# A change to a kernel

A Trainium2 kernel in raw Bass. Each change is traced through the code before it is run; then its result is given, and at the end why.

## The inputs

From the reference program:

~~~python
D_MODEL = 1024
BATCH = 1
SEQ = 256
DEPTH = 2
POOL_WINDOWS = (2, 4, 8, 16)
POOL_GROUP = 128
POOL_WIDTH = POOL_GROUP * len(POOL_WINDOWS)
ATTN_HEADS = 8
HEAD_DIM = 64
ATTN_WIDTH = ATTN_HEADS * HEAD_DIM
MOBA_BLOCK = 256
MOBA_TOPK = 3
Q_CHUNK = 64
RNN_BLOCKS = 10
RNN_BLOCK = 128
RNN_WIDTH = RNN_BLOCKS * RNN_BLOCK
RNN_CONV = 4
RG_C = 8.0
D_FF = 2816
FFN_CONV = 3
EPS = 1e-6
NEG_INF = -1e30
N_EVEN = (DEPTH + 1) // 2
N_ODD = DEPTH // 2
DEPTH_2 = 1
N_BRANCH = 4
D_MIX = D_MODEL // N_BRANCH
HEAD_A = 64
H_A = D_MIX // HEAD_A
LORA_W = 32
LORA_A = 32
LORA_V = 32
LORA_G = 64
LNX_EPS = 64e-5
CHUNK = 128
GROUP_B = 64
G_B = D_MIX // GROUP_B
CONV_K = 3
GROUP_D = 16
G_D = D_MIX // GROUP_D
N_STATE = 64
D_FF_2 = 4 * D_MODEL
LN_EPS = 1e-5
A_COLS = 3 * D_MIX + LORA_W + LORA_A + LORA_G
B_COLS = 2 * D_MIX
C_COLS = 3 * D_MIX
D_COLS = D_MIX
GATE_COLS = N_BRANCH * D_MODEL
OFF_B = A_COLS
OFF_C = OFF_B + B_COLS
OFF_D = OFF_C + C_COLS
OFF_G = OFF_D + D_COLS
def setup_inputs(seed=0):
    out = dict(first_inputs(seed))
    for name, value in second_inputs(seed + 1).items():
        if name != "x":
            out[name + "_2"] = value
    return out
def setup_inputs(seed=0):
    import zlib
    import numpy as np
    out = dict(_drawn_inputs(seed))
    spreads = {}
    factors = {'pa_q_gain': 5.107,
     'pa_k_gain': 5.546,
     'rg_conv_b': 2.992,
     'rg_b_a': 64.0,
     'rg_b_x': 47.717,
     'ffn_conv_b': 5.204,
     'rwkv_w2_2': 8.0,
     'rwkv_a0_2': 8.0,
     'rwkv_a2_2': 4.32,
     'rwkv_kk_2': 26.56,
     'rwkv_ka_2': 6.289,
     'rwkv_rk_2': 3.112,
     'rwkv_lnx_w_2': 8.0,
     'rwkv_lnx_b_2': 64.0,
     'sg_ln_w_2': 8.0,
     'sg_ln_b_2': 64.0,
     'sg_bs_2': 7.443,
     's5_a_re_2': 64.0,
     's5_a_im_2': 64.0,
     's5_b_re_2': 64.0,
     's5_b_im_2': 64.0,
     's5_c_re_2': 64.0,
     's5_c_im_2': 64.0,
     's5_log_dt_2': 64.0}
    for name, (base, spread) in spreads.items():
        noise = np.random.default_rng([zlib.crc32(name.encode()), seed]).standard_normal(out[name].shape)
        drawn = base * np.exp(spread * noise) if base else spread * noise
        out[name] = __import__('jax').numpy.asarray(drawn.astype(out[name].dtype))
    for name, factor in factors.items():
        out[name] = (out[name] * factor).astype(out[name].dtype)
    return out
~~~

## The kernel

This version passes the check below. Parts that the changes do not touch are left out, as marked.

~~~python
from contextlib import ExitStack
import concourse.bass as bass
import numpy as np
from concourse import mybir
F32 = mybir.dt.float32
F32R = mybir.dt.float32r
ALU = mybir.AluOpType
ACT = mybir.ActivationFunctionType
AX = mybir.AxisListType.X
MUL, ADD, SUB, MAX, MIN = ALU.mult, ALU.add, ALU.subtract, ALU.max, ALU.min
T = 256
TWO_PI = 6.283185307179586
# ... lines 13 to 61 left out
    st = np.zeros((128, 4, 8))
# ... lines 63 to 73 left out
EARLY = [
# ... lines 75 to 119 left out
    for at in PLAN:
# ... lines 121 to 139 left out
NR, NS, AHEAD = 6, 5, 3
class Signal:
# ... lines 142 to 144 left out
        self.sem, self.n, self.at = sem, 0, {}
    def up(self, key, by=1):
        self.n += by
        self.at[key] = self.n
        return self.sem, by
    def alias(self, key):
        self.at[key] = self.n
    def wait_ge(self, e, key=None):
        if not Signal.dry:
            v, k = self.n if key is None else self.at[key], (id(e), id(self))
            if Signal.passed.get(k, 0) < v:
                Signal.passed[k] = v
                e.wait_ge(self.sem, v)
class Blank:
    def then_inc(self, *_):
        return self
# ... lines 161 to 163 left out
    tensor_copy = reciprocal = memset = tensor_reduce = tensor_tensor_scan = dma_start = wait_ge = none
def build(nc, d, out):
    with ExitStack() as ctx:
        cnt = [0]
        def alloc(stack, name, shape, dt=F32):
            cnt[0] += 1
            return stack.enter_context(nc.sbuf_tensor(f"{name}_{cnt[0]}", shape, dt))
# ... lines 171 to 181 left out
        whi = [alloc(ctx, f"whi{i}", [128, 8, 128], F32R) for i in range(NS)]
        wlo = [alloc(ctx, f"wlo{i}", [128, 8, 128], F32R) for i in range(NS)]
# ... lines 184 to 191 left out
        mod = alloc(ctx, "mod", [128, 48])
        gsc = alloc(ctx, "gsc", [128, 2, 8])
# ... lines 194 to 202 stand in the diff
        sq = alloc(st, "sq", [128, 4, T])
        rq = alloc(st, "rq", [128, 2, T])
# ... lines 205 to 217 left out
        st.close()
        st = ExitStack()
        hidh = [alloc(st, "hidh", [128, 22, T], F32R)] * 2
        hidl = [alloc(st, "hidl", [128, 22, T], F32R)] * 2
# ... lines 222 to 229 stand in the diff
        rr = alloc(st, "rr", [128, 10, T])
        ii = alloc(st, "ii", [128, 10, T])
        yh = alloc(st, "yh", [128, 10, T], F32R)
# ... lines 233 to 239 stand in the diff
        hidl[1] = alloc(st, "hidl", [128, 22, T], F32R)
# ... lines 241 to 246 stand in the diff
        yin = alloc(st, "yin", [128, 8, T])
        lora = alloc(st, "lora", [128, 256])
        kr, bks, ve, al_ = (alloc(st, n, [128, 4, T]) for n in ("kr", "bks", "ve", "aald"))
        At, Rt, bn_, cs = (alloc(st, n, [128, 2, T]) for n in ("at", "rt", "bn", "cs"))
        lo_ = alloc(st, "lo", [128, T])
        omu, mid, en = (alloc(st, n, [128, 8]) for n in ("omu", "mid", "en"))
        s2 = ExitStack()
# ... lines 254 to 258 left out
        s2.close()
        s2 = ExitStack()
# ... lines 261 to 272 left out
        s2.close()
        st.close()
        st = ExitStack()
# ... lines 276 to 278 left out
        st.close()
# ... lines 280 to 303 left out
        cfr = [cf[:, n, :] for n in range(8)]
# ... lines 305 to 319 left out
        gslot, turns, before, held = {}, 0, {}, [None] * 3
# ... lines 321 to 333 left out
        high, low, through = signal("high"), signal("low"), signal("through")
        square, sum_v, sum_g, stat = signal("square"), signal("sum_dve"), signal("sum_pool"), signal("stat")
        mean, root, scaled, hhigh, hlow = (signal(n) for n in ("mean", "root", "scaled", "hhigh", "hlow"))
        modded, resid, plain, shifted = signal("modded"), signal("resid"), signal("plain"), signal("shifted")
        ada_pe, ada_act, ada_dve = signal("ada_pe"), signal("ada_act"), signal("ada_dve")
        par_act, par_dve = signal("s5par_act"), signal("s5par_dve")
        at_pe, at_act, at_dve = signal("attn_pe"), signal("attn_act"), signal("attn_dve")
        ff_act, ff_dve = signal("ffn_act"), signal("ffn_dve")
        rg_pe, rg_act, rg_dve, rg_pool = signal("rg_pe"), signal("rg_act"), signal("rg_dve"), signal("rg_pool")
# ... lines 343 to 359 left out
        def tensor_program(e):
# ... lines 361 to 363 left out
            def mm(o, l, r, start=True, stop=True):
                return e.matmul(o, l, r, start=start, stop=stop)
# ... lines 366 to 376 left out
            def give(key, s, ev):
                b = where[key]
                held.discard(b)
                freed[b] = s, ev
            def linear(w, ms, of, nk, need):
                outs = [take((w, m))[:, 0:T] for m in ms]
                for parts in zip(*(chunks(w, m, nk) for m in ms)):
                    k, n = parts[0][1:]
                    for q in range(n):
                        need(k + q)
                        rh, rl = of(k + q)
                        for (c, _, _), o in zip(parts, outs):
                            low.wait_ge(e, c)
                            j = turn[c] % NS
                            mm(o, whi[j][:, q, :], rh, k + q == 0, False)
                            mm(o, whi[j][:, q, :], rl, False, False)
                            t = mm(o, wlo[j][:, q, :], rh, False, k + q == nk - 1)
                            if q == n - 1:
                                t.then_inc(*through.up(c))
            def project(w, ms, n):
                linear(w, ms, lambda k: (hh[:, k, 0:T], hl[:, k, 0:T]), 8, lambda k: hlow.wait_ge(e, (n, "scaled", k)))
            def early(n):
                c = width(n)
                outs = [take(at)[:, 0:c] for at in EARLY[n]]
                for k in range(8):
                    hlow.wait_ge(e, (n, k))
                    for (w, m), o in zip(EARLY[n], outs):
                        at = tail(w, m)
                        low.wait_ge(e, at)
                        j = turn[at] % NS
                        mm(o, whi[j][:, k, :], hh[:, k, 0:c], k == 0, False)
                        mm(o, whi[j][:, k, :], hl[:, k, 0:c], False, False)
                        t = mm(o, wlo[j][:, k, :], hh[:, k, 0:c], False, k == 7)
                        if k == 7:
                            t.then_inc(*through.up(at))
                    if k < 7:
                        t.then_inc(*plain.up((n, k)))
                    if k == 1:
# ... lines 415 to 421 stand in the diff
                give(("stat", n), mean, n)
            def residual(n, w, nk, of, need, also=None):
                for ms in ([0, 1], [2], [3], [4], [5], [6], [7]) if nk == 8 else [[m] for m in range(8)]:
                    linear(w, ms, of, nk, need)
                    for m in ms:
                        give((w, m), resid, (n, m))
# ... lines 428 to 430 left out
            def mod_step():
# ... lines 432 to 437 left out
                for z in range(2):
# ... lines 439 to 444 left out
                    t.then_inc(*through.up(c))
# ... lines 446 to 537 left out
            def conv_ffn(l):
                w = f"ffn_w_in{l}"
                n = 2 * l + 1
                early(n)
                for i, at in enumerate(EARLY[n]):
                    give(at, ff_dve, (l, "lift", i))
                project(w, [23, 2], n)
                give((w, 23), ff_dve, (l, "g", 1))
                give((w, 2), ff_dve, (l, "u", 2))
                for m in range(2, 22):
                    if m > 2:
                        project(w, [m], n)
                        give((w, m), ff_dve, (l, "u", m))
                    project(w, [m + 22], n)
                    give((w, m + 22), ff_dve, (l, "g", m))
                    if m in ADA_IN[l]:
                        mod_step()
                def also(m):
                    mod_turn()
                residual(2 * l + 2, f"ffn_w_out{l}", 22, pair(hidh[l], hidl[l]), lambda k: ff_dve.wait_ge(e, (l, "lo", k)), also)
            def rglru():
                def ri(m):
                    p, p2 = take(("r", m)), take(("i", m))
                    wab_in.wait_ge(e, "all")
                    rg_dve.wait_ge(e, ("x", m))
                    mm(p[:, 0:T], wab[:, m, :], xr[:, m, :]).then_inc(*rg_pe.up(("r", m)))
                    mm(p2[:, 0:T], wab[:, 10 + m, :], xr[:, m, :]).then_inc(*rg_pe.up(("i", m)))
                    give(("r", m), rg_act, ("r", m))
                    give(("i", m), rg_act, ("i", m))
                early(2)
                for m in range(3):
                    give(("rg_w_in", m + 10), rg_dve, ("lift", m))
                for m in range(3, 10):
                    if m == 3:
                        project("rg_w_in", [13, 14], 2)
                    elif m > 4:
                        project("rg_w_in", [m + 10], 2)
                    give(("rg_w_in", m + 10), rg_dve, ("x", m))
                    for i in RI[m]:
                        ri(i)
                    if m in ADA_RG[0]:
                        mod_step()
                for m in range(10):
                    project("rg_w_in", [m], 2)
                    give(("rg_w_in", m), rg_act, ("gate", m))
                    mod_turn()
                    if m in ADA_RG[1]:
                        mod_step()
# ... lines 586 to 606 stand in the diff
                landed[c % NR].wait_ge(e, c)
                {0: rw_dve, 1: sg_dve, 2: sv_dve, 3: s5_act}[n].wait_ge(e, "y")
# ... lines 609 to 611 left out
                t.then_inc(*through.up(c))
                give(("yw", m, n), mx_dve, ("prod", m, n))
            def mixers():
                def column(m):
                    if m == 0:
                        project("w_in", [0, 1], 4)
                    elif m != 1 and m not in lifted:
# ... lines 619 to 621 left out
                    elif m < 11:
                        give(("w_in", m), sg_act, ("in", m - 7))
                    elif m < 15:
                        give(("w_in", m), sv_act, ("in", m - 11))
                    elif m < 17:
# ... lines 627 to 629 left out
                def merge(m, n):
                    c = 19 + 8 * n + m
                    project("w_in", [c], 4)
                    give(("w_in", c), mx_act, ("gate", m, n))
# ... lines 634 to 830 left out
                steps = {"R": rwkv(), "S": s5(), "G": sg()}
# ... lines 832 to 854 left out
            conv_ffn(0)
            rglru()
            conv_ffn(1)
# ... lines 858 to 861 left out
        def used(e, c):
            if order[c][0] == "rg_w_out" and order[c][2] == 9:
                rg_pe.wait_ge(e, ("out", 7))
            else:
                through.wait_ge(e, c)
        def scalar_program(e):
            split = [0]
            ada = [0]
            def act(o, i, func, scale=1.0, bias=0.0, acc=None):
                return e.activation(o, i, func, bias=bias, scale=scale, accum_out=acc)
            def feed(c):
                while split[0] < min(c + AHEAD + 2, len(order)):
                    n = split[0]
                    split[0] += 1
                    if n in turn:
# ... lines 877 to 880 left out
                        act(whi[j % NS][:, 0:nk, :], ring[n % NR][:, 0:nk, :], ACT.Copy).then_inc(*high.up(n))
            def out_of(w, m, nk=8):
                through.wait_ge(e, tail(w, m, nk))
                return ps[where[w, m]][:, 0:T]
            def gather(n, m):
                if m == 0:
                    if n:
                        stat.wait_ge(e, n - 1)
# ... lines 889 to 899 stand in the diff
                act(rst[:, :], rst[:, :], ACT.Sqrt).then_inc(*root.up(n))
            def high_of_h(n, m):
                last_h = {1: ("pa_w_in", 3), 2: ("ffn_w_in0", 43), 3: ("rg_w_in", 9), 4: ("ffn_w_in1", 43), 5: ("w_in", 26)}
                if n and m == 0:
                    through.wait_ge(e, tail(*last_h[n]))
                    if n > 3:
                        ada_dve.wait_ge(e, "gsc")
                        sh = mod[:, 24 * (n - 4):24 * (n - 4) + 8].unsqueeze(2).to_broadcast([128, 8, 2])
                        act(hh[:, :, T:T + 2], sh, ACT.Copy).then_inc(*hhigh.up((n, "shift")))
                act(hh[:, m, 0:T], x[:, m, :], ACT.Copy, gain(n, m)).then_inc(*hhigh.up((n, m)))
            def h_tiles(n):
                stats(n)
                for k in range(8):
# ... lines 913 to 919 left out
                    else:
                        through.wait_ge(e, tail(*EARLY[n][2]))
                    act(hh[:, k, 0:T], r, ACT.Copy).then_inc(*hhigh.up((n, "scaled", k)))
                    if k in (3, 6):
                        feed(first(n) + k // 3)
            def residual(n, w, nk, also=None):
                for ms in ([0, 1], [2], [3], [4], [5], [6], [7]) if nk == 8 else [[m] for m in range(8)]:
                    feed(tail(w, ms[-1], nk))
                    for m in ms:
                        resid.wait_ge(e, (n, m))
# ... lines 930 to 936 left out
            def mod_step():
# ... lines 938 to 942 left out
                if k == 7:
                    through.wait_ge(e, c)
                    if r:
                        ada_pe.wait_ge(e, r - 1)
                    act(mrow[:, :], ps[where["ada", r]][:, :], ACT.Copy).then_inc(*ada_act.up(r))
            def s5_params():
                dt, mag, ph = cpar[0], cpar[2], cpar[3]
                act(dt, P("s_ldt", 0, 8), ACT.Exp).then_inc(*par_act.up("dt"))
                par_dve.wait_ge(e, "mag")
                act(mag, mag, ACT.Exp).then_inc(*par_act.up("mag"))
# ... lines 953 to 955 left out
                act(cpar[8], cpar[8], ACT.Sin, 6.283185).then_inc(*par_act.up("cos"))
                act(cpar[9], ph, ACT.Sin, 6.283185).then_inc(*par_act.up("sin"))
                yield
                yield
                yield
                yield
# ... lines 962 to 968 stand in the diff
                    act(cosT[:, n, :], z, ACT.Sin, 6.283185).then_inc(*par_act.up(("cos", n)))
                    yield
            steps = s5_params()
            def pool_attn():
# ... lines 973 to 975 left out
                def head_norm(i):
                    r = rq[:, i % 2, :]
                    at_dve.wait_ge(e, ("hm", i))
                    act(r, r, ACT.Sqrt).then_inc(*at_act.up(("hr", i)))
# ... lines 980 to 989 left out
                for ms in ([7, 8], [9], [10], [11], [12], [13], [14], [15]):
                    feed(tail("pa_w_in", ms[-1]))
                    for m in ms:
                        if m < 12:
                            square_of(m - 4)
                    for i in HEAD_NORMS[ms[-1]]:
                        head_norm(i)
                    if ms[0] > 11:
                        act(vf[:, ms[0] - 12, :], out_of("pa_w_in", ms[0]), ACT.Copy).then_inc(*at_act.up(("v", ms[0] - 12)))
                def values():
                    for z in range(2):
                        at_pe.wait_ge(e, ("vt", z))
                        act(vt[:, z, :], ps[where["vt", z]][:, :], ACT.Copy).then_inc(*at_act.up(("vt", z)))
# ... lines 1003 to 1046 left out
            def conv_ffn(l):
                w = f"ffn_w_in{l}"
                zu_, zg_ = zu[l], zg[l]
                stat.wait_ge(e, 2 * l + 1)
                h_tiles(2 * l + 1)
                def last_tap(z, nm, m, src, slot):
                    if slot > 2:
                        ff_dve.wait_ge(e, (l, "lo", slot - 3))
                    act(z[:, slot % 3, :], src, ACT.Identity, P(f"ffn_cw{l}", 88 + m), P(f"ffn_cb{l}", m)).then_inc(*ff_act.up((l, nm, slot)))
                def behind(m):
                    if m >= 2:
                        k = m - 2
                        ff_dve.wait_ge(e, (l, "mul", k))
                        act(hidh[l][:, k, :], zg_[:, k % 3, :], ACT.Copy).then_inc(*ff_act.up((l, "hi", k)))
                    if 1 <= m <= 22:
                        k = m - 1
                        z = zg_[:, k % 3, :]
                        ff_dve.wait_ge(e, (l, "g", k))
                        act(z, z, ACT.Gelu_apprx_tanh).then_inc(*ff_act.up((l, "gelu", k)))
                for m in range(22):
                    if m < 2:
                        ff_dve.wait_ge(e, (l, "lift", 2 * m))
                        last_tap(zu_, "u", m, zl[l][:, 2 * m, :], m)
                    else:
                        feed(tail(w, m))
                        last_tap(zu_, "u", m, out_of(w, m), m)
                    if m == 0:
                        ff_dve.wait_ge(e, (l, "lift", 1))
                        last_tap(zg_, "g", 22, zl[l][:, 1, :], 0)
                    else:
                        feed(tail(w, m + 22))
                        last_tap(zg_, "g", m + 22, out_of(w, m + 22), m)
                    behind(m)
                    if m in ADA_IN[l]:
                        mod_step()
# ... lines 1082 to 1090 stand in the diff
                residual(2 * l + 2, f"ffn_w_out{l}", 22, also)
            def rglru():
                stat.wait_ge(e, 2)
                e.dma_start(wab[:, :, :], d["rg_wab"]).then_inc(*wab_in.up("all", 16))
                h_tiles(2)
                def last_tap(m):
                    if m < 3:
                        rg_dve.wait_ge(e, ("lift", m))
                    act(xr[:, m, :], xl[:, m, :] if m < 3 else out_of("rg_w_in", m + 10), ACT.Identity, P("rg_cw", 30 + m), P("rg_cb", m)).then_inc(*rg_act.up(("x", m)))
                def ri(m):
                    rg_pe.wait_ge(e, ("r", m))
                    act(rr[:, m, :], ps[where["r", m]][:, 0:T], ACT.Sigmoid, bias=P("rg_ba", m)).then_inc(*rg_act.up(("r", m)))
                    rg_pe.wait_ge(e, ("i", m))
                    act(ii[:, m, :], ps[where["i", m]][:, 0:T], ACT.Sigmoid, bias=P("rg_bx", m)).then_inc(*rg_act.up(("i", m)))
                for m in range(3):
                    last_tap(m)
                def decays(ms):
                    for m in ms:
# ... lines 1109 to 1126 stand in the diff
                    for i in RI[m]:
                        ri(i)
                    if m in ADA_RG[0]:
                        mod_step()
                for m in range(10):
                    feed(tail("rg_w_in", m))
                    act(gate[:, m, :], out_of("rg_w_in", m), ACT.Copy).then_inc(*rg_act.up(("gate", m)))
                    if m in ADA_RG[1]:
# ... lines 1135 to 1147 stand in the diff
                            gather(3, m)
                            high_of_h(3, m)
                    feed(number["rg_w_out", 0, k])
                feed(first(3))
# ... lines 1152 to 1157 stand in the diff
                h_tiles(4)
                def column(m):
                    feed(tail("w_in", m))
                    if m < 7:
                        o = lo_[:, :] if m == 6 else (fr, fk, fv)[m // 2][:, m % 2, :]
                        rw_dve.wait_ge(e, ("lift", m) if m in lifted else "omu")
                        act(o, lifted[m] if m in lifted else out_of("w_in", m), ACT.Copy, omu[:, m:m + 1]).then_inc(*rw_act.up(("mix", m)))
                    elif m < 11:
                        act((gu, gv)[(m - 7) // 2][:, (m - 7) % 2, :], out_of("w_in", m), ACT.Gelu_apprx_tanh).then_inc(*sg_act.up(("in", m - 7)))
                    elif m < 15:
                        act((cb, cc_)[(m - 11) // 2][:, (m - 11) % 2, :], out_of("w_in", m), ACT.Copy).then_inc(*sv_act.up(("in", m - 11)))
                    elif m < 17:
# ... lines 1170 to 1172 left out
                    else:
                        act(yd[:, m - 17, :], out_of("w_in", m), ACT.Copy).then_inc(*s5_act.up(("u", m - 17)))
                def merge(m, n):
                    c = 19 + 8 * n + m
                    feed(tail("w_in", c))
                    if n == 0:
                        s5_dve.wait_ge(e, ("turned back", m))
                        act(ga[:, m, :], out_of("w_in", c), ACT.Sigmoid).then_inc(*mx_act.up(("gate", m, 0)))
# ... lines 1181 to 1185 left out
                    act(gt[i], out_of("w_in", c), ACT.Sigmoid).then_inc(*mx_act.up(("gate", m, n)))
# ... lines 1187 to 1271 left out
                steps = {"R": rwkv(), "S": s5(), "G": sg()}
# ... lines 1273 to 1285 left out
            def relu_ffn():
                stat.wait_ge(e, 5)
                h_tiles(5)
                def high_of(m):
                    ff_act.wait_ge(e, (2, "sq", m))
                    act(hid2h[:, m, :], zz[:, m % 4, :], ACT.Copy).then_inc(*ff_act.up((2, "hi", m)))
# ... lines 1292 to 1317 left out
                gather(0, m)
            feed(first(0))
# ... lines 1320 to 1329 stand in the diff
        def vector_program(e):
            split = [0]
            ada = {"n": 0, "late": None}
            def tt(o, a, b, op):
                return e.tensor_tensor(o, a, b, op)
            def ts(o, a, s1, s2, op0, op1=None):
                return e.tensor_scalar(o, a, s1, None, op0) if s2 is None else e.tensor_scalar(o, a, s1, s2, op0, op1)
            def stt(o, a, s, b, op0, op1):
                return e.scalar_tensor_tensor(out=o, in0=a, scalar=s, in1=b, op0=op0, op1=op1)
            def low_of(lo, src, hi):
                return tt(lo, src, hi.bitcast(F32), SUB)
            def feed(c):
                while split[0] < min(c + AHEAD + 1, len(order)):
                    n = split[0]
                    split[0] += 1
                    if n in turn:
                        nk, j = order[n][3], turn[n] % NS
                        high.wait_ge(e, n)
                        low_of(wlo[j][:, 0:nk, :], ring[n % NR][:, 0:nk, :], whi[j][:, 0:nk, :]).then_inc(*low.up(n))
            def out_of(w, m, nk=8):
                through.wait_ge(e, tail(w, m, nk))
                return ps[where[w, m]][:, 0:T]
            def stats(n):
                stat.wait_ge(e, n)
                ts(rst[:, :], ps[where["stat", n]][:, 0:T], 1.0 / 1024, 1e-6, MUL, ADD).then_inc(*mean.up(n))
                root.wait_ge(e, n)
                e.reciprocal(rst[:, :], rst[:, :]).then_inc(*mean.up(("rst", n)))
            def low_of_h(n, m):
                if n > 3 and m == 0:
                    sh = mod[:, 24 * (n - 4):24 * (n - 4) + 8].unsqueeze(2).to_broadcast([128, 8, 2])
                    hhigh.wait_ge(e, (n, "shift"))
                    low_of(hl[:, :, T:T + 2], sh, hh[:, :, T:T + 2]).then_inc(*hlow.up((n, "shift")))
                hhigh.wait_ge(e, (n, m))
                stt(hl[:, m, 0:T], x[:, m, :], gain(n, m), hh[:, m, 0:T].bitcast(F32), MUL, SUB).then_inc(*hlow.up((n, m)))
# ... lines 1364 to 1393 left out
            def add_squares(n, m):
                square.wait_ge(e, (n, m))
                sum_v.wait_ge(e)
                tt(sqa[:, :], sqa[:, :], sqt[:, m % 2, :], ADD).then_inc(*sum_v.up((n, m)))
# ... lines 1398 to 1423 left out
            def round_off(a, tmp):
                par_dve.wait_ge(e)
                ts(tmp, a, ROUND, ROUND, ADD, SUB).then_inc(*par_dve.up("round"))
                par_dve.wait_ge(e)
                return tt(a, a, tmp, SUB)
            def s5_params():
# ... lines 1430 to 1455 left out
                par_act.wait_ge(e, "sin")
                tt(c[8], c[8], mag, MUL).then_inc(*par_dve.up("re"))
                par_dve.wait_ge(e)
                ts(c[8], c[8], 1.0, None, SUB).then_inc(*par_dve.up("re"))
# ... lines 1460 to 1465 left out
                e.reciprocal(c[10], c[10]).then_inc(*par_dve.up("den"))
# ... lines 1467 to 1484 left out
                ts(c[13], ph, big, big, ADD, SUB).then_inc(*par_dve.up("coarse"))
                par_dve.wait_ge(e)
                tt(c[14], ph, c[13], SUB).then_inc(*par_dve.up("fine"))
                consts_in.wait_ge(e, "all")
# ... lines 1489 to 1507 stand in the diff
            def pool_attn():
                e.memset(u[:, :, 0:16], 0.0)
                e.memset(ta[:, 0:16], 0.0)
                e.memset(tb[:, 0:16], 0.0).then_inc(*at_dve.up("zeros"))
                ts(gq[:, :], P("q_gain"), 0.125, None, MUL).then_inc(*at_dve.up("gq"))
                def head_norm(i):
# ... lines 1514 to 1517 left out
                    ts(r, ps[where["hn", i]][:, 0:T], 1.0 / 64, 1e-6, MUL, ADD).then_inc(*at_dve.up(("hm", i)))
                    at_act.wait_ge(e, ("hr", i))
                    e.reciprocal(r, r).then_inc(*at_dve.up(("hi", i)))
                    at_dve.wait_ge(e)
                    p = qk[:, i, :] if i < 3 else out_of("pa_w_in", 4 + i)
                    stt(qk[:, i, :], p, gq[:, :] if i < 4 else P("k_gain"), r, MUL, MUL).then_inc(*at_dve.up(("qk", i)))
# ... lines 1524 to 1526 left out
                for ms in ([7, 8], [9], [10], [11], [12], [13], [14], [15]):
                    feed(tail("pa_w_in", ms[-1]))
                    for i in HEAD_NORMS[ms[-1]]:
# ... lines 1530 to 1583 left out
                def also(m):
                    next(steps, None)
# ... lines 1586 to 1589 left out
            def decay():
                c = cfr
                lam = P("rg_lam", 0, 10)
                ts(c[0], lam, -1.0, 0.0, MUL, MAX).then_inc(*rg_dve.up("c0"))
                ts(c[1], lam, -1.0, None, MUL).then_inc(*rg_dve.up("c1"))
# ... lines 1595 to 1597 left out
                rg_act.wait_ge(e, "c1")
                ts(c[2], c[1], 2.0, None, ADD).then_inc(*rg_dve.up("c2"))
                rg_dve.wait_ge(e)
                e.reciprocal(c[2], c[2]).then_inc(*rg_dve.up("c2"))
# ... lines 1602 to 1606 left out
                ts(c[3], c[2], 1.0 / 17, 1.0 / 15, MUL, ADD).then_inc(*rg_dve.up("c3"))
                for n in (13, 11, 9, 7, 5, 3, 1):
# ... lines 1609 to 1611 left out
                    ts(c[3], c[3], 1.0 / n, None, ADD).then_inc(*rg_dve.up("c3"))
                rg_dve.wait_ge(e)
                tt(c[3], c[3], c[1], MUL).then_inc(*rg_dve.up("c3"))
                rg_dve.wait_ge(e)
# ... lines 1616 to 1621 stand in the diff
            def conv_ffn(l):
                w = f"ffn_w_in{l}"
                zu_, zg_ = zu[l], zg[l]
                stat.wait_ge(e, 2 * l + 1)
                h_tiles(2 * l + 1)
                for i in range(3):
                    lift(zl[l][:, i, :], 2 * l + 1, i).then_inc(*ff_dve.up((l, "lift", i)))
                def taps(z, nm, m, src, slot):
                    ff_act.wait_ge(e, (l, nm, slot))
                    stt(z[:, slot % 3, 1:], src[:, 0:T - 1], P(f"ffn_cw{l}", 44 + m), z[:, slot % 3, 1:], MUL, ADD).then_inc(*ff_dve.up((l, nm, "mid", slot)))
                    ff_dve.wait_ge(e)
                    stt(z[:, slot % 3, 2:], src[:, 0:T - 2], P(f"ffn_cw{l}", m), z[:, slot % 3, 2:], MUL, ADD).then_inc(*ff_dve.up((l, nm, slot)))
                def behind(m):
                    if m >= 2:
                        k = m - 2
                        ff_act.wait_ge(e, (l, "hi", k))
                        low_of(hidl[l][:, k, :], zg_[:, k % 3, :], hidh[l][:, k, :]).then_inc(*ff_dve.up((l, "lo", k)))
                    if 1 <= m <= 22:
                        k = m - 1
                        z = zg_[:, k % 3, :]
                        ff_act.wait_ge(e, (l, "gelu", k))
                        tt(z, z, zu_[:, k % 3, :], MUL).then_inc(*ff_dve.up((l, "mul", k)))
                for m in range(22):
                    if m > 1:
                        feed(tail(w, m))
                    taps(zu_, "u", m, out_of(w, m) if m > 1 else zl[l][:, 2 * m, :], m)
                    if m:
                        feed(tail(w, m + 22))
                    taps(zg_, "g", m + 22, out_of(w, m + 22) if m else zl[l][:, 1, :], m)
                    behind(m)
                    if m in ADA_IN[l]:
                        mod_step()
# ... lines 1654 to 1662 stand in the diff
                    if l == 1 and m == 0:
                        for n, nm in enumerate(("norm_mix2", "norm_ffn2")):
                            ada_dve.wait_ge(e)
                            stt(gsc[:, n, :], mod[:, 24 * n + 8:24 * n + 16], 1.0, P(nm, 0, 8), ADD, MUL).then_inc(*ada_dve.up("gsc"))
                residual(2 * l + 2, f"ffn_w_out{l}", 22, also)
            def rglru():
                stat.wait_ge(e, 2)
                def taps(m):
                    src = xl[:, m, :] if m < 3 else out_of("rg_w_in", m + 10)
                    rg_act.wait_ge(e, ("x", m))
                    for s in (1, 2, 3):
                        stt(xr[:, m, s:], src[:, 0:T - s], P("rg_cw", (3 - s) * 10 + m), xr[:, m, s:], MUL, ADD).then_inc(*rg_dve.up(("x", m, s)))
                        rg_dve.wait_ge(e)
# ... lines 1676 to 1700 stand in the diff
                for m in range(3):
                    taps(m)
# ... lines 1703 to 1707 left out
                for m in range(10):
                    feed(tail("rg_w_in", m))
# ... lines 1710 to 1727 stand in the diff
                    feed(number["rg_w_out", 0, k])
                feed(first(3))
            def mixers():
# ... lines 1731 to 1733 left out
                ts(omu[:, 0:7], P("mu", 0, 7), -1.0, 1.0, MUL, ADD)
                ts(omu[:, 7:8], P("mu", 0, 1), 0.0, None, MUL).then_inc(*rw_dve.up("omu"))
                for i, (_, m) in enumerate(EARLY[4]):
# ... lines 1737 to 1739 left out
                    ts(lifted[m], lifted[m], shw[:, i:i + 1], None, ADD).then_inc(*rw_dve.up(("lift", m)))
                def column(m):
                    feed(tail("w_in", m))
                    if m < 7:
# ... lines 1744 to 1747 left out
                        stt(o[:, 1:], p[:, 0:T - 1], P("mu", m), o[:, 1:], MUL, ADD).then_inc(*rw_dve.up(("shift", m)))
                    elif 14 < m < 17:
# ... lines 1750 to 1755 left out
                        for s in (1, 2):
                            stt(y[:, s:], ci[:, 0:T - s], P("cw", (2 - s) * 2 + j), y[:, s:], MUL, ADD).then_inc(*sv_dve.up(("tap", j, s)))
# ... lines 1758 to 1984 left out
                steps = {"R": rwkv(), "S": s5(), "G": sg()}
# ... lines 1986 to 1992 left out
                for m in range(8):
# ... lines 1994 to 1996 left out
                    through.wait_ge(e, c)
                    mx_act.wait_ge(e, ("gate", m, 0))
# ... lines 1999 to 2002 left out
                    low_of(mgl[:, m, :], g, mgh[:, m, :]).then_inc(*mx_dve.up(("ml", m)))
                residual(5, "w_o", 8)
            def relu_ffn():
# ... lines 2006 to 2009 left out
                def low_of_hid(m):
                    ff_act.wait_ge(e, (2, "hi", m))
                    low_of(hid2l[:, m, :], zz[:, m % 4, :], hid2h[:, m, :]).then_inc(*ff_dve.up((2, "lo", m)))
# ... lines 2013 to 2022 left out
            for m in range(1, 7):
                add_squares(0, m)
# ... lines 2025 to 2028 left out
            tt(cpar[15], cpar[15], P("c", 0, 8), MUL).then_inc(*ada_dve.up("silu"))
            ada_dve.wait_ge(e)
# ... lines 2031 to 2040 stand in the diff
            mean.wait_ge(e, ("rst", 6))
            for k in range(8):
                stt(x[:, k, :], x[:, k, :], P("final_g", k), rst[:, :], MUL, MUL).then_inc(*fin.up(k))
        def gpsimd_program(e):
            def add_squares(n):
                for m in range(1, 7):
                    square.wait_ge(e, (n, m))
                    sum_g.wait_ge(e)
                    e.tensor_tensor(sqa[:, :], sqa[:, :], sqt[:, m % 2, :], ADD).then_inc(*sum_g.up((n, m)))
            add_squares(1)
            add_squares(2)
# ... lines 2052 to 2057 stand in the diff
        def sync_program(e):
            e.dma_start(vec[:, :], d["vec"]).then_inc(*vecs_in.up("all", 16))
            for m in range(8):
                e.dma_start(x[:, m, :], d["xT"][:, m, :]).then_inc(*xin[m].up(m, 16))
            for n, (w, m, k, nk) in enumerate(order):
                i = n % NR
                if n >= NR:
                    if n - NR in turn:
                        low.wait_ge(e, n - NR)
                    else:
                        through.wait_ge(e, n - NR)
                if w == "rg_w_out":
                    src, dst = d[w][k], ring[i][:, :, :].rearrange("p a b -> p (a b)")
                elif w == "ada_w":
# ... lines 2072 to 2080 left out
        signals = (*xin, *landed, vecs_in, ones_in, consts_in, pool_in, wab_in, lora_in, s5_in, sg_in, x_out, high, low, through,
                   square, sum_v, sum_g, stat, mean, root, scaled, hhigh, hlow, modded, resid, plain, shifted, ada_pe, ada_act, ada_dve,
                   par_act, par_dve, at_pe, at_act, at_dve, ff_act, ff_dve, rg_pe, rg_act, rg_dve, rg_pool, mx_act, mx_dve,
# ... lines 2084 to 2106 left out
def lay(i):
# ... lines 2108 to 2149 left out
    sc = np.stack([a["s5_c_re_2"][0], a["s5_c_im_2"][0]]).reshape(2, 8, 2, 16, 64)
# ... lines 2151 to 2166 left out
~~~

## The check

Each version is built for the chip and then run in the instruction-level simulator with its race detector on. The run must end, and the outputs must be finite and agree with the reference within bounds. A version can fail by a data race, a semaphore race, a deadlock, NaN or inf, wrong values, a read of memory that it has not written, or a refusal by the build. The simulator fills memory that was never written with NaN and refuses most reads of bytes that still belong to an earlier tile.

## Change 1, to the kernel above

~~~diff
--- before.py
+++ after.py
@@ -194,9 +194,6 @@
         cf = alloc(ctx, "cf", [128, 8, 10])
         sc32 = alloc(ctx, "sc32", [128, 8, 32])
         mrow = alloc(ctx, "mrow", [128, 512])
-        s5s = ExitStack()
-        pw_ = alloc(s5s, "w", [128, 4, T])
-        ptmp = alloc(s5s, "tmp", [128, T])
         st = ExitStack()
         u = alloc(st, "u", [128, 4, 16 + T])
         qk = alloc(st, "qk", [128, 8, T])
@@ -222,8 +219,9 @@
         zu = [alloc(st, "zu", [128, 3, T])] * 2
         zg = [alloc(st, "zg", [128, 3, T])] * 2
         zl = [alloc(st, "zl", [128, 3, T])] * 2
+        pw_ = [alloc(st, "w", [128, 4, T])] * 2
+        ptmp = [alloc(st, "tmp", [128, T])] * 2
         st.close()
-        s5s.close()
         st = ExitStack()
         gate = alloc(st, "gate", [128, 10, T])
         xr = alloc(st, "xr", [128, 10, T])
@@ -233,7 +231,7 @@
         yl = alloc(st, "yl", [128, 10, T], F32R)
         wab = alloc(st, "wab", [128, 20, 128])
         xl = alloc(st, "xl", [128, 3, T])
-        sc = alloc(st, "sc", [128, 2, T])
+        sc = alloc(st, "sc", [128, 4, T])
         st.close()
         st = ExitStack()
         hidh[1] = alloc(st, "hidh", [128, 22, T], F32R)
@@ -241,6 +239,8 @@
         zu[1] = alloc(st, "zu", [128, 3, T])
         zg[1] = alloc(st, "zg", [128, 3, T])
         zl[1] = alloc(st, "zl", [128, 3, T])
+        pw_[1] = alloc(st, "w", [128, 4, T])
+        ptmp[1] = alloc(st, "tmp", [128, T])
         st.close()
         st = ExitStack()
         pm = alloc(st, "pm", [128, 8, T])
@@ -415,7 +415,7 @@
                         stats(n)
             def stats(n):
                 p = take(("stat", n))
-                (sum_v if n in (0, 3) else sum_g).wait_ge(e, (n, 6))
+                (sum_g if n else sum_v).wait_ge(e, (n, 6))
                 mm(p[:, 0:T], ones, sqa[:, :], True, False)
                 square.wait_ge(e, (n, 7))
                 mm(p[:, 0:T], ones, sqt[:, 2, :], False).then_inc(*stat.up(n))
@@ -586,21 +586,21 @@
                     for i in RI[m + 10]:
                         ri(i)
                 outs = [take(("rg_w_out", m)) for m in range(8)]
-                for k in range(10):
+                at = [(k, m) for k in range(8) for m in range(8)] + [(k, m) for m in range(8) for k in (8, 9)]
+                for k, m in at:
                     c = number["rg_w_out", 0, k]
                     j = turn[c] % NS
                     low.wait_ge(e, c)
                     rg_dve.wait_ge(e, ("yl", k))
-                    for m, p in enumerate(outs):
-                        o, a, z = p[:, 0:T], whi[j][:, m, :], wlo[j][:, m, :]
-                        mm(o, a, yh[:, k, :], k == 0, False)
-                        mm(o, a, yl[:, k, :], False, False)
-                        t = mm(o, z, yh[:, k, :], False, k == 9)
-                        if k == 9:
-                            t.then_inc(*rg_pe.up(("out", m)))
-                            give(("rg_w_out", m), resid, (3, m))
-                        elif m == 7:
-                            t.then_inc(*through.up(c))
+                    o, a, z = outs[m][:, 0:T], whi[j][:, m, :], wlo[j][:, m, :]
+                    mm(o, a, yh[:, k, :], k == 0, False)
+                    mm(o, a, yl[:, k, :], False, False)
+                    t = mm(o, z, yh[:, k, :], False, k == 9)
+                    if k == 9:
+                        t.then_inc(*rg_pe.up(("out", m)))
+                        give(("rg_w_out", m), resid, (3, m))
+                    elif m == 7:
+                        t.then_inc(*through.up(c))
             def y_of(m, n):
                 c = number["yw", m, YW[n][0]]
                 p = take(("yw", m, n))
@@ -889,11 +889,11 @@
                     act(sqa[:, :], x[:, 0, :], ACT.Square).then_inc(*square.up((n, 0)))
                     return
                 if 2 < m < 7:
-                    (sum_v if n in (0, 3) else sum_g).wait_ge(e, (n, m - 2))
+                    (sum_g if n else sum_v).wait_ge(e, (n, m - 2))
                 elif n:
                     stat.wait_ge(e, n - 1)
                 act(sqt[:, 2 if m == 7 else m % 2, :], x[:, m, :], ACT.Square).then_inc(*square.up((n, m)))
-                if m == 5 and n not in (0, 3):
+                if m == 5 and n:
                     act(dmy[:, :], C("ones", 0, 1), ACT.Sqrt)
             def stats(n):
                 mean.wait_ge(e, n)
@@ -962,7 +962,7 @@
                 yield
                 yield
                 for n in range(8):
-                    a, z = pw_[:, 2 * (n % 2), :], pw_[:, 2 * (n % 2) + 1, :]
+                    a, z = (pw_[n // 4][:, 2 * (n % 2) + v, :] for v in range(2))
                     yield
                     par_dve.wait_ge(e, ("cos", n))
                     act(sinT[:, n, :], a, ACT.Sin, 6.283185).then_inc(*par_act.up(("sin", n)))
@@ -1082,9 +1082,7 @@
                 behind(22)
                 behind(23)
                 def also(m):
-                    if l == 0:
-                        next(steps, None)
-                        next(steps, None)
+                    next(steps, None)
                     if l == 0 and m == 3:
                         rg_dve.wait_ge(e, "c1")
                         act(cfr[1], cfr[1], ACT.Exp).then_inc(*rg_act.up("c1"))
@@ -1109,18 +1107,23 @@
                         rg_pool.wait_ge(e, ("ix", m))
                         rg_dve.wait_ge(e, "cf")
                         act(xr[:, m, :], rr[:, m, :], ACT.Tanh, cfr[5][:, m:m + 1]).then_inc(*rg_act.up(("tanh", m)))
-                        rg_act.wait_ge(e, ("tanh", m))
+                        if m > 3:
+                            rg_dve.wait_ge(e, ("size", m - 4))
+                        act(sc[:, m % 4, :], rr[:, m, :], ACT.Exp, cfr[6][:, m:m + 1]).then_inc(*rg_act.up(("square", m)))
+                        rg_act.wait_ge(e)
                         act(rr[:, m, :], rr[:, m, :], ACT.Exp, cfr[4][:, m:m + 1]).then_inc(*rg_act.up(("decay", m)))
                 def roots(ms):
                     for m in ms:
-                        rg_dve.wait_ge(e, ("size", m))
-                        act(xr[:, m, :], xr[:, m, :], ACT.Sqrt).then_inc(*rg_act.up(("root", m)))
-                def scans(ms):
+                        rg_dve.wait_ge(e, ("size", m + 1))
+                        act(xr[:, m:m + 2, :], xr[:, m:m + 2, :], ACT.Sqrt).then_inc(*rg_act.up(("root", m)))
+                        rg_act.alias(("root", m + 1))
+                def gelus(ms):
                     for m in ms:
                         rg_act.wait_ge(e, ("gate", m))
                         act(gate[:, m, :], gate[:, m, :], ACT.Gelu_apprx_tanh).then_inc(*rg_act.up(("gelu", m)))
-                        rg_dve.wait_ge(e, ("y", m))
-                        act(yh[:, m, :], gate[:, m, :], ACT.Copy).then_inc(*rg_act.up(("yh", m)))
+                def high_of_y(m):
+                    rg_dve.wait_ge(e, ("y", m))
+                    act(yh[:, m, :], gate[:, m, :], ACT.Copy).then_inc(*rg_act.up(("yh", m)))
                 for m in range(3, 10):
                     feed(tail("rg_w_in", m + 10))
                     last_tap(m)
@@ -1135,13 +1138,14 @@
                         mod_step()
                     for i in RI[m + 10]:
                         ri(i)
-                    roots({3: (0, 1, 2), 5: (3, 4, 5), 7: (6, 7), 9: (8, 9)}.get(m, ()))
-                    decays({0: (0, 1, 2), 2: (3, 4, 5), 4: (6, 7), 6: (8, 9)}.get(m, ()))
-                    if m >= 7:
-                        scans((m - 7,))
-                scans((3,))
+                    decays({2: (0, 1, 2, 3), 3: (4, 5, 6), 4: (7, 8, 9)}.get(m, ()))
+                    roots({5: (0, 2), 6: (4, 6), 7: (8,)}.get(m, ()))
+                    gelus({7: (0, 1), 8: (2, 3, 4), 9: (5, 6, 7, 8, 9)}.get(m, ()))
+                    if m > 7:
+                        high_of_y(m - 8)
                 for k in range(10):
-                    scans(range(4 + k, min(10, 5 + k)))
+                    if k < 8:
+                        high_of_y(k + 2)
                     if k == 9:
                         for m in range(8):
                             resid.wait_ge(e, (3, m))
@@ -1152,6 +1156,7 @@
             def mixers():
                 stat.wait_ge(e, 4)
                 consts_in.wait_ge(e, "all")
+                par_act.wait_ge(e, ("cos", 7))
                 for o, src, done, key in ((lora[:, :], "lora", lora_in, "all"), (bd[:, :, :, :], "s5b", s5_in, "b"), (cd[:, :, :, :], "s5c", s5_in, "all"),
                                           (ws[:, :, :], "sg_ws", sg_in, "ws"), (bs_[:, 0:2, :], "sg_bs", sg_in, "all")):
                     e.dma_start(o, d[src]).then_inc(*done.up(key, 16))
@@ -1320,10 +1325,10 @@
             act(cpar[15], P("c", 0, 8), ACT.Sigmoid).then_inc(*ada_act.up("sig"))
             pool_attn()
             conv_ffn(0)
+            rglru()
+            conv_ffn(1)
             for _ in steps:
                 pass
-            rglru()
-            conv_ffn(1)
             mixers()
             relu_ffn()
             stats(6)
@@ -1489,19 +1494,20 @@
                 yield
                 yield
                 for n in range(8):
-                    a, z = pw_[:, 2 * (n % 2), :], pw_[:, 2 * (n % 2) + 1, :]
+                    a, z = (pw_[n // 4][:, 2 * (n % 2) + v, :] for v in range(2))
+                    tmp = ptmp[n // 4][:, :]
                     par_dve.wait_ge(e)
                     if n > 1:
                         par_act.wait_ge(e, ("cos", n - 2))
                     ts(a, C("iota"), c[13][:, n:n + 1], None, MUL).then_inc(*par_dve.up(("a", n)))
-                    round_off(a, ptmp[:, :]).then_inc(*par_dve.up(("a", n)))
+                    round_off(a, tmp).then_inc(*par_dve.up(("a", n)))
                     par_dve.wait_ge(e)
                     stt(a, C("iota"), c[14][:, n:n + 1], a, MUL, ADD).then_inc(*par_dve.up(("a", n)))
-                    round_off(a, ptmp[:, :]).then_inc(*par_dve.up(("a", n)))
+                    round_off(a, tmp).then_inc(*par_dve.up(("a", n)))
                     yield
                     par_dve.wait_ge(e)
                     ts(z, a, 0.25, None, ADD).then_inc(*par_dve.up(("z", n)))
-                    round_off(z, ptmp[:, :]).then_inc(*par_dve.up(("cos", n)))
+                    round_off(z, tmp).then_inc(*par_dve.up(("cos", n)))
                     yield
                 par_act.wait_ge(e, ("cos", 7))
             steps = s5_params()
@@ -1616,6 +1622,7 @@
                 stt(c[3], c[3], 2.0, c[0], MUL, ADD).then_inc(*rg_dve.up("c3"))
                 rg_dve.wait_ge(e)
                 ts(c[4], c[3], -8.0, None, MUL).then_inc(*rg_dve.up("c4"))
+                ts(c[6], c[3], -16.0, None, MUL).then_inc(*rg_dve.up("c6"))
                 ts(c[5], c[3], 8.0, None, MUL).then_inc(*rg_dve.up("cf"))
                 yield
             decays = decay()
@@ -1654,9 +1661,7 @@
                 behind(22)
                 behind(23)
                 def also(m):
-                    if l == 0:
-                        next(steps, None)
-                        next(steps, None)
+                    next(steps, None)
                     mod_turn()
                     if l == 0 and m in (2, 4):
                         next(decays)
@@ -1676,25 +1681,22 @@
                     rg_dve.alias(("x", m))
                 def sizes(ms):
                     for m in ms:
-                        s = sc[:, m % 2, :]
-                        rg_act.wait_ge(e, ("decay", m))
-                        ts(s, xr[:, m, :], 1.0, None, ADD).then_inc(*rg_dve.up(("plus", m)))
-                        rg_dve.wait_ge(e)
-                        e.reciprocal(s, s).then_inc(*rg_dve.up(("inv", m)))
-                        rg_dve.wait_ge(e)
-                        stt(xr[:, m, :], xr[:, m, :], 2.0, s, MUL, MUL).then_inc(*rg_dve.up(("size", m)))
-                def scans(ms):
-                    for m in ms:
-                        rg_act.wait_ge(e, ("root", m))
-                        rg_pool.wait_ge(e, ("ix", m))
-                        tt(ii[:, m, :], ii[:, m, :], xr[:, m, :], MUL).then_inc(*rg_dve.up(("b", m)))
-                        rg_dve.wait_ge(e)
-                        e.tensor_tensor_scan(xr[:, m, :], rr[:, m, :], ii[:, m, :], 0.0, MUL, ADD).then_inc(*rg_dve.up(("scan", m)))
-                        rg_act.wait_ge(e, ("gelu", m))
-                        rg_dve.wait_ge(e)
-                        tt(gate[:, m, :], gate[:, m, :], xr[:, m, :], MUL).then_inc(*rg_dve.up(("y", m)))
-                        rg_act.wait_ge(e, ("yh", m))
-                        low_of(yl[:, m, :], gate[:, m, :], yh[:, m, :]).then_inc(*rg_dve.up(("yl", m)))
+                        rg_act.wait_ge(e, ("square", m))
+                        stt(xr[:, m, :], sc[:, m % 4, :], 1.0, xr[:, m, :], ADD, MUL).then_inc(*rg_dve.up(("size", m)))
+                def scan(m):
+                    rg_act.wait_ge(e, ("root", m))
+                    rg_pool.wait_ge(e, ("ix", m))
+                    tt(ii[:, m, :], ii[:, m, :], xr[:, m, :], MUL).then_inc(*rg_dve.up(("b", m)))
+                    rg_dve.wait_ge(e)
+                    rg_act.wait_ge(e, ("decay", m))
+                    e.tensor_tensor_scan(xr[:, m, :], rr[:, m, :], ii[:, m, :], 0.0, MUL, ADD).then_inc(*rg_dve.up(("scan", m)))
+                def times_gate(m):
+                    rg_act.wait_ge(e, ("gelu", m))
+                    rg_dve.wait_ge(e)
+                    tt(gate[:, m, :], gate[:, m, :], xr[:, m, :], MUL).then_inc(*rg_dve.up(("y", m)))
+                def low_of_y(m):
+                    rg_act.wait_ge(e, ("yh", m))
+                    low_of(yl[:, m, :], gate[:, m, :], yh[:, m, :]).then_inc(*rg_dve.up(("yl", m)))
                 h_tiles(2)
                 for m in range(3):
                     lift(xl[:, m, :], 2, m).then_inc(*rg_dve.up(("lift", m)))
@@ -1710,18 +1712,24 @@
                     mod_turn()
                     if m in ADA_RG[1]:
                         mod_step()
-                    sizes(((), (0, 1), (2,), (3, 4), (5,), (6,), (7,), (8,), (9,), ())[m])
-                    if m >= 7:
-                        scans((m - 7,))
-                scans((3,))
+                    sizes({2: (0, 1), 3: (2, 3, 4), 4: (5, 6, 7), 5: (8, 9)}.get(m, ()))
+                    for i in {6: (0, 1), 7: (2,), 8: (3,), 9: (4,)}.get(m, ()):
+                        scan(i)
+                    if m > 7:
+                        times_gate(m - 8)
+                    if m == 9:
+                        low_of_y(0)
                 for k in range(10):
-                    scans(range(4 + k, min(10, 5 + k)))
+                    if k < 5:
+                        scan(k + 5)
+                    if k < 8:
+                        times_gate(k + 2)
+                    if k < 9:
+                        low_of_y(k + 1)
                     if k == 9:
                         for m in range(8):
                             rg_pe.wait_ge(e, ("out", m))
                             add_to_x(3, m, ps[where["rg_w_out", m]][:, 0:T])
-                            if 1 < m < 8:
-                                add_squares(3, m - 1)
                             if m:
                                 low_of_h(3, m - 1)
                         low_of_h(3, 7)
@@ -2031,10 +2039,10 @@
             e.tensor_copy(sc32[:, :, :], cpar[15].unsqueeze(2).to_broadcast([128, 8, 32])).then_inc(*ada_dve.up("sc32"))
             pool_attn()
             conv_ffn(0)
+            rglru()
+            conv_ffn(1)
             for _ in steps:
                 pass
-            rglru()
-            conv_ffn(1)
             mixers()
             relu_ffn()
             stats(6)
@@ -2052,6 +2060,7 @@
             for m in range(10):
                 rg_act.wait_ge(e, ("i", m))
                 e.tensor_tensor(ii[:, m, :], ii[:, m, :], xr[:, m, :], MUL).then_inc(*rg_pool.up(("ix", m)))
+            add_squares(3)
             add_squares(4)
             add_squares(5)
             add_squares(6)
~~~

### Trace

1. Hunks in order.
 - Allocation: `s5s` goes. `pw_`/`ptmp` move to the tails of the two FFN stacks. `sc` grows to 4 slots.
 - Tensor: `stats(3)` waits on `sum_g`. The `rg_w_out` order becomes k 0..7 over all m, then k 8, 9 per m.
 - Scalar: `gather` waits and the `dmy` guard change, `pw_[n // 4]` is indexed, `also` takes one step for each l. A second Exp goes into `sc`, roots run in pairs, gelus are apart from `high_of_y`, and `mixers` waits for `("cos", 7)`. The drain of `steps` moves after `conv_ffn(1)`.
 - Vector: the same `steps` moves, new `c[6]`, one-op `sizes`, split `scan`/`times_gate`/`low_of_y`, and no `add_squares(3)`.
 - GpSimd: `add_squares(3)` is added before 4.

2. Space. FFN 0's stack per partition: hidh 22, hidl 22, zu, zg, zl 3 each, w 4, tmp 1 = 58 KiB, against 53 plus the old 5 below it. The rglru stack is 60 + 10 + 3 + 4 = 77 KiB against 75. The stacks under them start 5 KiB lower or at the same base. Growth is 2 KiB at most, and the total cannot be formed from the print.

3. Who shares `pw_` bytes? In stack offsets w is 53..57 and tmp 57..58 KiB. `yl` is 50..60 KiB in rglru, so it lies over `pw_[0]`. Its writer first passes `rg_act.wait_ge(e, ("yh", m))`, issued by ScalarE long after the last Sin on `pw_[0]`. ScalarE is a strict FIFO, and the consumed counts cover that Sin. In FFN 1, `pw_[1]` lies over `yl`, which TensorE reads. VectorE passed `rg_pe.wait_ge(e, ("out", m))` for all m in `rglru`, so those reads are over.

4. Do n = 0..3 fall in FFN 0 and n = 4..7 in FFN 1? Each n costs two yields on both engines. Eight `also` calls per FFN give eight advances, which is four values of n. The old code took 16 in FFN 0 and finished there. This fits if the loop begins at FFN 0's first `also`; some prefix yields (lines 953-955, 1430-1484) are left out. On the old count the generator was just finished by 16, so it fits.

5. Step waits in FFN 1. n=4 waits cos 2 and n=5 waits cos 3, both issued in FFN 0. n=6 at m=4 waits cos 4, which ScalarE issues in `also(1)`. n=7 at m=6 waits cos 5, issued in `also(3)`. ScalarE needs "gsc" at m=0; VectorE gives it in `also(0)` after a step that waits only for cos 2. No cycle. `a`, `z` and `tmp` are each written before being read.

6. Leaving FFN 1. `mixers` on ScalarE starts DMAs over the stack bytes. Could a Sin still be reading `pw_[1]`? `par_act.wait_ge(e, ("cos", 7))` closes it, and VectorE's last `round_off` was already awaited through `par_dve` for that Sin. VectorE ends its generator with the same `("cos", 7)` wait.

7. `c[6]` = -16·c3 is incremented between "c4" and "cf". ScalarE waits "cf", a later count of the same signal. `cf` has 8 columns, so index 6 exists. The formula: with u = 8·c3·r, tanh(u)(1 + e^(-2u)) = 1 - e^(-2u). The old one was 2t/(1+t), the same value. The new `stt` computes (sc + 1)·xr, which matches.

8. `decays`: Tanh reads rr, the second Exp reads rr into `sc[:, m % 4]`, then `rg_act.wait_ge(e)` precedes the in-place Exp. Slot reuse: m=4 waits size 0, m=9 waits size 5. `sizes` waits "square", which follows "tanh" in count, so xr is ready.

9. Columns. ScalarE: col 2 does 0..3, col 3 does 4..6 (needs sizes 0, 1, 2), col 4 does 7..9 (needs 3, 4, 5). VectorE: col 2 sizes 0, 1; col 3 2..4; col 4 5..7; col 5 8, 9. Size 4 needs square 4, which needs size 0. Size 5 needs square 5, from col 3. No circle. Is "ix" 9 available by col 4? It needs `ri(9)` issued by then, from `RI`, which is left out. The x tile 9 is ready before col 0, and the old code needed only 6, 7 at col 4. Nothing printed decides it.

10. `roots`: start 0 waits size 1, then writes xr 0..1, and the alias gives root 1 the same count. Starts 0, 2 at col 5, 4, 6 at col 6, 8 at col 7 cover all ten. Scans 0, 1 run at col 6, 2 at 7, 3 at 8, 4 at 9, then 5..9 at k = 0..4. Each waits root, ix, its own product, and decay. No later root touches a scanned tile.

11. Gate: gelus 0, 1 at col 7, 2..4 at col 8, 5..9 at col 9, after copy 9 is issued, each behind the wait for its own copy. `times_gate` 0 at col 8, 1 at col 9, 2..9 at k = 0..7. `high_of_y` has the same schedule. `low_of_y` 0 at col 9, 1..9 at k = 0..8. All ten yl exist before VectorE waits for "out".

12. Tensor loop. Chunks 8 and 9 stay live together. Their lows come from VectorE's feeds at k=5 and 6. ScalarE's feed at k reaches chunk k+4 and needs the slot of k-1. At k=8 this is chunk 7, given at (7, 7). The slot of chunk 8 is wanted only after ScalarE's k=9 block, and `through.up` comes at (8, 7). Chunk 9's release is "out" 7. Each m has its own bank with one `k == 0` start, so regrouping leaves `has_written` intact. Banks are given in the same m order.

13. Sum 3. ScalarE writes sqa after stat 2; GpSimd adds m = 1..6 in SBUF, each after `square` and its own `sum_g` wait. `gather(3, m)` for m = 3..6 waits `sum_g` (3, m-2), and TensorE waits (3, 6). GpSimd's order is 1, 2, the ix loop, 3, 4: the order of need. The vector waits that left guarded only its own adds.

14. Weighing. No printed line shows a fault. The riskiest new access is the DMA over `pw_[1]` in mixers, closed by the added `("cos", 7)` wait. The remaining doubts are the unseen `RI` table and the prefix yields. The forecast is a pass.

Verdict before the run: it passes the check (chance of passing: 83 in 100).

### Result

The version passed the check. It also gave the right result on a Trainium2 chip.

## Why change 1 passed

A near version failed with a data race:

~~~text
RaceCondition: Single-core race (core 0)
WRITE(bs_105) without proper synchronization with prior op READ(w_74) which is Activation instruction #680, but this WRITE is only synchronized with Activation instructions through #679. The current op is SDMA packets on HWDGE queue of Activation (qActDynamicHW) engines 0,1,2,3,4,5,6,7,8,9,10,11,12,13,14,15 (#9 on engine 0).
Prior Instruction I-2270 : ACT Activation wait:S[s_s5par_dve]>=103 out=[dt.float32@sinT_29_set+1792:[[2048, 128], [1, 256]]] in=[dt.float32@w_74_set+512:[[1024, 128], [1, 256]], 0, 6.283185, 0] func=ActivationFunctionType.Sin  update:S[s_s5par_act]++1
[cut]
~~~

From that version to this one:

~~~diff
--- before.py
+++ after.py
@@ -1157,4 +1157,5 @@
                 stat.wait_ge(e, 4)
                 consts_in.wait_ge(e, "all")
+                par_act.wait_ge(e, ("cos", 7))
                 for o, src, done, key in ((lora[:, :], "lora", lora_in, "all"), (bd[:, :, :, :], "s5b", s5_in, "b"), (cd[:, :, :, :], "s5c", s5_in, "all"),
                                           (ws[:, :, :], "sg_ws", sg_in, "ws"), (bs_[:, 0:2, :], "sg_bs", sg_in, "all")):
~~~

The weak point is the pair of Sins for n = 7, which read `pw_[1]`. That buffer sits at the end of the second FFN stack, whose bytes the mixer tensors reuse, and the late steps now run in `conv_ffn(1)` or in the drain right after it. `mixers` then issues DMAs from the same engine: `e.dma_start(o, d[src])`. The added `par_act.wait_ge(e, ("cos", 7))` keeps this right. `("cos", 7)` is raised after the Sin into `sinT[:, 7, :]` on the same signal, so the wait covers both readers.

The near version lacked only that line. Its message names the pair: WRITE(bs_105), a DMA on qActDynamicHW, against READ(w_74) by Activation #680, with synchronization only through #679. The output offset 1792 is 7·256, so n = 7; the input offset 512 is slot 2, which is `a` for odd n. The final `("cos", 7)` wait in the vector generator holds VectorE and not ScalarE's DMA issue, and `stat.wait_ge(e, 4)` did not reach #680.

The deciding rule comes from the message: program order on ScalarE does not order a DMA write behind an earlier activation's read. The Trainium skill's PSUM page supports it: the sequencer waits for earlier instructions to be dispatched, not completed. Whether the near version would corrupt data on a chip is not run.

The trace in hindsight. The forecast was right. Step 6 decided it: it asked whether a Sin could still read `pw_[1]` and closed that with the added wait, the same read the message names.

One claim in step 4 is unsupported: "the generator was just finished by 16". The printed code also drained it with `for _ in steps: pass` right after `conv_ffn(0)`, and some prefix yields are left out, so the count of 16 proves no finish. The split of n = 0..3 and n = 4..7 is therefore likely, not shown. The message does show the n = 7 Sin reading `w_74`.

Step 9 left `RI` open and step 2 left the space total open; the pass settles both for this version. Step 12 also rests partly on the left-out slot wait in ScalarE's `feed`. The other steps' recounted numbers hold.

To carry over. When scratch moves into a stack whose bytes are reused by DMAs issued from the engine that reads the scratch, check that a wait or an explicit drain on this engine covers its own last read before it issues them; another engine's wait alone does not serve.
